# A change to a kernel

A Trainium2 kernel in Tile for eight cores. Each change is traced through the code before it is run; then its result is given, and at the end why.

## The inputs

From the reference program:

~~~python
D_MODEL = 1024
BATCH = 1
SEQ = 2048
DEPTH = 1
D_RNN = D_MODEL
H_R = 16
DH_R = D_RNN // H_R
RG_C = 8.0
CONV_W = 4
D_M = D_MODEL
H_M = 4
DH_M = D_M // H_M
CHUNK = 128
IN_SIZES = [D_RNN, D_RNN, D_M, D_M, D_M, H_M, H_M, D_MODEL, D_MODEL]
D_IN = sum(IN_SIZES)
EPS = 1e-6
kernel_name = "hybrid_rglru_mlstm_gated_block"
_drawn_inputs = setup_float32
def setup_float32(seed: int = 0) -> dict:
    key = jax.random.key(0)
    ks = jax.random.split(key, 24)
    L = DEPTH
    nrm = lambda k, shape, scale: jax.random.normal(k, shape, jnp.float32) * scale
    u = jax.random.uniform(ks[9], (L, D_RNN), jnp.float32, minval=0.9, maxval=0.999)
    s = u ** (1.0 / RG_C)
    rg_lambda = jnp.log(s) - jnp.log1p(-s)
    ml_b_f = jnp.broadcast_to(jnp.linspace(3.0, 6.0, H_M, dtype=jnp.float32), (L, H_M)) + nrm(ks[16], (L, H_M), 0.01)
    return {
        "x": nrm(ks[0], (BATCH, SEQ, D_MODEL), 1.0),
        "g_pre": 1.0 + nrm(ks[1], (L, D_MODEL), 0.05),
        "w_in": nrm(ks[2], (L, D_MODEL, D_IN), D_MODEL ** -0.5),
        "rg_conv_w": nrm(ks[3], (L, CONV_W, D_RNN), CONV_W ** -0.5),
        "rg_conv_b": nrm(ks[4], (L, D_RNN), 0.02),
        "rg_w_a": nrm(ks[5], (L, H_R, DH_R, DH_R), DH_R ** -0.5),
        "rg_b_a": nrm(ks[6], (L, D_RNN), 0.02),
        "rg_w_x": nrm(ks[7], (L, H_R, DH_R, DH_R), DH_R ** -0.5),
        "rg_b_x": nrm(ks[8], (L, D_RNN), 0.02),
        "rg_lambda": rg_lambda,
        "ml_conv_w": nrm(ks[10], (L, CONV_W, D_M), CONV_W ** -0.5),
        "ml_conv_b": nrm(ks[11], (L, D_M), 0.02),
        "ml_w_q": nrm(ks[12], (L, H_M, DH_M, DH_M), DH_M ** -0.5),
        "ml_w_k": nrm(ks[13], (L, H_M, DH_M, DH_M), DH_M ** -0.5),
        "ml_w_v": nrm(ks[14], (L, H_M, DH_M, DH_M), DH_M ** -0.5),
        "ml_b_i": nrm(ks[15], (L, H_M), 0.1),
        "ml_b_f": ml_b_f,
        "ml_norm_g": 1.0 + nrm(ks[17], (L, D_M), 0.05),
        "ml_skip": 1.0 + nrm(ks[18], (L, D_M), 0.05),
        "w_branch_r": nrm(ks[19], (L, D_RNN, D_MODEL), D_RNN ** -0.5),
        "w_branch_m": nrm(ks[20], (L, D_M, D_MODEL), D_M ** -0.5),
        "w_out": nrm(ks[21], (L, D_MODEL, D_MODEL), D_MODEL ** -0.5),
        "g_post": 1.0 + nrm(ks[22], (L, D_MODEL), 0.05),
    }
def setup_float32(seed=0):
    import zlib
    import numpy as np
    out = dict(_drawn_inputs(seed))
    spreads = {}
    factors = {'rg_b_a': 54.384,
     'rg_b_x': 48.522,
     'ml_conv_b': 3.142,
     'ml_b_i': 64.0,
     'ml_skip': 3.763,
     'ml_norm_g': 4.118}
    for name, (base, spread) in spreads.items():
        noise = np.random.default_rng([zlib.crc32(name.encode()), seed]).standard_normal(out[name].shape)
        drawn = base * np.exp(spread * noise) if base else spread * noise
        out[name] = __import__('jax').numpy.asarray(drawn.astype(out[name].dtype))
    for name, factor in factors.items():
        out[name] = (out[name] * factor).astype(out[name].dtype)
    return out
def setup_inputs():
    return {k: jnp.asarray(v).astype(jnp.bfloat16) for k, v in setup_float32(0).items()}
~~~

## The kernel

This version passes the check below. Lines that stand in the diff are not repeated here, as marked.

~~~python
# ... lines 1 to 4 stand in the diff
def input_shard_spec():
    vec = (None, HEADS)
    return {
        "rg_conv_w": (None, None, HEADS),
        "rg_conv_b": vec,
        "rg_w_a": (None, HEADS, None, None),
        "rg_b_a": vec,
        "rg_w_x": (None, HEADS, None, None),
        "rg_b_x": vec,
        "rg_lambda": vec,
        "ml_conv_w": (None, None, HEADS),
        "ml_conv_b": vec,
        "ml_w_q": (None, HEADS, None, None),
        "ml_w_k": (None, HEADS, None, None),
        "ml_w_v": (None, HEADS, None, None),
        "ml_norm_g": vec,
        "ml_skip": vec,
    }
EPS = 1e-6
G8 = [list(range(8))]
def kernel(tc, ins, outs):
    nc = tc.nc
    bf, f32 = mybir.dt.bfloat16, mybir.dt.float32
    ACT = mybir.ActivationFunctionType
    OP = mybir.AluOpType
    AX = mybir.AxisListType
    out = outs[0]
    pid = nc.partition_id()
    half = pid // 4
    head = pid % 4
    eye = np.eye(128, dtype=np.float32)
    tri = np.triu(np.ones((128, 128), np.float32))
    cons_np = np.concatenate([eye, tri, np.ones((128, 128), np.float32)], axis=1)
    fl = np.zeros((8, 128, 8), np.float32)
    for r in range(8):
# ... lines 40 to 94 stand in the diff
            nc.sync.dma_start(out=w_qkv[n][:], in_=ins[n][0, 0, :, :].rearrange("(k p) e -> p k e", p=128))
# ... lines 96 to 156 stand in the diff
                nc.vector.tensor_scalar(xs[:n, :], src, rs[:n, :], scale_extra, OP.mult, OP.mult)
            tp = pt.tile([128, 8, 128], bf, name="tp", tag="tr")
# ... lines 159 to 168 stand in the diff
                nc.tensor.matmul(p[:], lhsT=w[:, k, mt * 128:(mt + 1) * 128], rhs=xT[:, k, nh * 512:(nh + 1) * 512], start=(k == 0), stop=(k == 7))
            return p
        def proj_halo(w, dst):
            for mt in range(2):
# ... lines 173 to 214 stand in the diff
        nc.scalar.activation(lab[:], lab[:], ACT.Exp, scale=-1.0)
        lln = wk.tile([128, 10], f32, name="lln", tag="lln", bufs=1)
        nc.scalar.activation(lln[:], lab[:], ACT.Ln, bias=1.0)
        nc.vector.tensor_scalar(lf[:], lf[:], 0.0, None, OP.min)
        nc.vector.tensor_tensor(lf[:], lf[:], lln[:], OP.subtract)
        s4 = T([128, 3, 2], f32, "s4")
        for j, m in enumerate((4.0, 8.0, -4.0)):
            nc.vector.tensor_scalar(s4[:, j, :], lf[:, 8:10], m, None, OP.mult)
        fp = mmps()
        nc.tensor.matmul(fp[:, 0:8], lhsT=tri_f, rhs=lf[:, 0:8], start=True, stop=True)
        nc.tensor.matmul(fp[:, 8:16], lhsT=ones_f, rhs=lf[:, 0:8], start=True, stop=True)
        fs = T([128, 16], f32, "fs")
        nc.vector.tensor_copy(fs[:], fp[:, 0:16])
        cum = T([128, 8], f32, "cum")
        nc.vector.tensor_tensor_scan(cum[:], fs[:, 8:16], nbig[:].to_broadcast([128, 8]), 0.0, OP.add, OP.max)
        F = T([128, 8], f32, "F")
        nc.vector.tensor_tensor(F[:], cum[:], fs[:, 8:16], OP.subtract)
# ... lines 232 to 242 stand in the diff
        nc.vector.tensor_tensor(sc[:, 0:1], cum[:, 7:8], L[:, 1023:1024], OP.add)
        nc.vector.tensor_scalar(sc[:, 1:2], L[:, 1023:1024], 0.0, cum[:, 7:8], OP.max, OP.add)
        scr = T([128, 8, 2], f32, "scr")
        with tc.collective(replica_groups=G8, shared_outs=[scr[:]], sems=1) as cc:
            n = cc.remote_dma_broadcast_einops(scr[:], sc[:], remote_sem=cc.sems[0], repeat="R p f -> S p R f")
            cc.wait_inc(cc.sems[0], n, acquire=[scr[:]])
        wg = T([128, 8], f32, "wg")
        nc.vector.tensor_tensor(wg[:], g[:], Lend[:], OP.subtract)
        nc.scalar.activation(wg[:], wg[:], ACT.Exp, bias=l64[:])
# ... lines 252 to 259 stand in the diff
                p = mmps()
                for wi in range(4):
                    nc.tensor.matmul(p[:], lhsT=dg_m[:, mt, wi, :], rhs=mx[:, mt, nh * 512 + wi:nh * 512 + wi + 512], start=(wi == 0), stop=False)
                nc.tensor.matmul(p[:], lhsT=cbr[:, mt * 128:(mt + 1) * 128], rhs=onesr[:], start=False, stop=True)
                th = wk.tile([128, 512], bf, name="thc", tag="thc")
                nc.scalar.activation(th[:], p[:], ACT.Tanh, scale=0.5)
                nc.vector.scalar_tensor_tensor(c2[:, mt, nh * 512:(nh + 1) * 512], th[:], 1.0, p[:], OP.add, OP.mult)
        rx = proj_conv_in(w_rx, "rx")
        rg2 = T([128, 4, 2, 1024], bf, "rg2", "b16b")
        u, iu, hs = rg2[:, 0], rg2[:, 1], rg2[:, 2]
        y_r = rg2[:, 3].rearrange("p m (s j) -> p (m s j)", j=128).rearrange("p (s m j) -> p s m j", s=8, m=2)
        rg1 = T([128, 4, 2, 1024], bf, "rg1", "b16c")
        aa = rg1[:, 0:2].rearrange("p a m j -> p (a m j)").bitcast(f32).rearrange("p (m j) -> p m j", m=2)
        b2, sz_r = rg1[:, 2], rg1[:, 3]
        for nh in range(2):
            for mt in range(2):
# ... lines 276 to 287 stand in the diff
            for k in range(2):
# ... lines 289 to 331 stand in the diff
            n = cc.remote_dma_broadcast_einops(hrv[:], hend[:], remote_sem=cc.sems[0], repeat="R p f -> S p R f")
            cc.wait_inc(cc.sems[0], n, acquire=[hrv[:]])
        def zgate(w, s):
            for nh in range(2):
                for mt in range(2):
                    p = proj(w, nh, mt)
                    th = wk.tile([128, 512], bf, name="thz", tag="thc")
# ... lines 339 to 359 stand in the diff
        enm = T([128, 8], f32, "enm")
        nc.vector.tensor_scalar(enm[:], lt[:, 0:8], sin[:, 1:2], None, OP.max)
        nc.vector.tensor_tensor(enm[:], enm[:], F[:], OP.add)
        nc.scalar.activation(enm[:], enm[:], ACT.Exp, scale=-1.0)
        nc.vector.tensor_scalar(L[:], L[:], sin[:, 1:2], None, OP.max)
        M = L
# ... lines 366 to 379 stand in the diff
        q2 = T([128, 2, 1024], bf, "q2")
        for nh in range(2):
            sl = slice(nh * 512, (nh + 1) * 512)
            for mt in range(2):
                p = mmps()
                for k in range(2):
                    nc.tensor.matmul(p[:], lhsT=w_qkv["ml_w_k"][:, k, mt * 128:(mt + 1) * 128], rhs=c2[:, k, sl], start=(k == 0), stop=(k == 1))
                nc.scalar.mul(kT[:, mt, sl], p[:], 1.0 / 64)
                p = mmps()
                for k in range(2):
                    nc.tensor.matmul(p[:], lhsT=w_qkv["ml_w_q"][:, k, mt * 128:(mt + 1) * 128], rhs=c2[:, k, sl], start=(k == 0), stop=(k == 1))
# ... lines 391 to 396 stand in the diff
        rd = T([128, 8], f32, "rd")
        y_m = T([128, 8, 2, 128], bf, "y_m", "c2")
# ... lines 399 to 406 stand in the diff
            p = mmps()
            for cc_ in range(4):
                c = hf * 4 + cc_
                cs = slice(c * 128, (c + 1) * 128)
# ... lines 411 to 416 stand in the diff
                p = mmps()
                nc.tensor.matmul(p[:, 0:257], lhsT=PT[:, c, :], rhs=va[:, c, :], start=True, stop=False)
                if c:
                    for d in range(2):
# ... lines 421 to 430 stand in the diff
            hsl = slice(hf * 4, hf * 4 + 4)
            nc.vector.reciprocal(rd[:, hsl], rd[:, hsl])
            rstd = wk.tile([128, 4], f32, name="rstd", tag="rstd")
            nc.vector.tensor_tensor(rstd[:], rd[:, hsl], rd[:, hsl], OP.mult)
            nc.vector.tensor_tensor(rstd[:], rstd[:], mv[:, hsl, 1], OP.mult)
            nc.vector.tensor_scalar(rstd[:], rstd[:], 4.0 * EPS, None, OP.add)
            nc.gpsimd.tensor_tensor(rstd[:], rstd[:], mhalf[:], OP.pow)
            nc.vector.tensor_tensor(rstd[:], rstd[:], rd[:, hsl], OP.mult)
# ... lines 439 to 479 stand in the diff
            for e in range(2):
                for d in range(8):
                    nc.tensor.matmul(pq[e][:], lhsT=yT[:, d, t * 128:(t + 1) * 128], rhs=w_out[:, d, e * 512:(e + 1) * 512], start=(d == 0), stop=(d == 7))
                jk = wk.tile([128, 512], bf, name="jk", tag="t512")
# ... lines 484 to 498 stand in the diff
~~~

## The check

Each version is built for the chip and then run in the instruction-level simulator with its race detector on. The run must end, and the outputs must be finite and agree with the reference within bounds. A version can fail by a data race, a semaphore race, a deadlock, NaN or inf, wrong values, a read of memory that it has not written, or a refusal by the build. The simulator fills memory that was never written with NaN and refuses most reads of bytes that still belong to an earlier tile. Tile gives a tile its slot at its first write; tiles of one tag take their slots in the order in which the code first writes them, while other ready work may be reordered; a deadlock over slots is found when the kernel is built.

## Change 1, to the kernel above

~~~diff
--- before.py
+++ after.py
@@ -1,4 +1,6 @@
+import contextlib
 import math
+import ml_dtypes
 import numpy as np
 from concourse import bass, mybir
 HEADS = ("core_b", "hbm")
@@ -40,55 +42,65 @@
         fl[r, :, 0] = r // 4
         fl[r, :, 1 + r % 4] = 1.0
     cons_d = nc.inline_tensor(cons_np, name="cons_tab")
+    consb_d = nc.inline_tensor(np.concatenate([eye, tri], axis=1).astype(ml_dtypes.bfloat16), name="consb_tab")
     flag_d = nc.inline_tensor(fl.reshape(8 * 128, 8), name="flag_tab")
     x = ins["x"]
     w_in = ins["w_in"]
     def wseg(off, n):
         return w_in[0, :, bass.ds(off, n)].rearrange("(k p) c -> p k c", p=128)
-    import contextlib
     with contextlib.ExitStack() as es:
         P = es.enter_context(tc.sbuf_pool(name="per", bufs=1))
         wk = es.enter_context(tc.sbuf_pool(name="wk", bufs=2))
         ps = es.enter_context(tc.psum_pool(name="ps", bufs=4))
+        pf = es.enter_context(tc.psum_pool(name="pf", bufs=2))
         pt = es.enter_context(tc.psum_pool(name="pt", bufs=2))
-        pst = es.enter_context(tc.psum_pool(name="pst", bufs=1))
         def T(shape, dt, name, tag=None):
             return P.tile(shape, dt, name=name, tag=tag or name)
         def mmps(name="mm"):
             return ps.tile([128, 512], f32, name=name, tag="mm")
-        xts = []
-        for i in range(8):
-            xt = wk.tile([128, 1024], bf, name="xt", tag="xt", bufs=3)
-            nc.sync.dma_start(out=xt[:], in_=x[0, bass.ds(half * 1024 + i * 128, 128), :])
-            xts.append(xt)
-            if i == 0:
-                cons = T([128, 384], f32, "cons")
-                nc.sync.dma_start(out=cons[:], in_=cons_d[:, :])
-                flag = T([128, 8], f32, "flag")
-                nc.sync.dma_start(out=flag[:], in_=flag_d[bass.ds(pid * 128, 128), :])
-                prow = T([16, 256], bf, "prow")
-                for r, n in enumerate(["rg_conv_b", "rg_b_a", "rg_b_x", "rg_lambda", "ml_conv_b", "ml_norm_g", "ml_skip"]):
-                    nc.gpsimd.dma_start(out=prow[8 + r:9 + r, :], in_=ins[n][:, :])
-                nc.gpsimd.dma_start(out=prow[0:4, :], in_=ins["rg_conv_w"][0, :, :])
-                nc.gpsimd.dma_start(out=prow[4:8, :], in_=ins["ml_conv_w"][0, :, :])
-                nc.gpsimd.dma_start(out=prow[15:16, :], in_=ins["ml_skip"][:, :])
-                grow = T([8, 128], bf, "grow")
-                nc.gpsimd.dma_start(out=grow[:], in_=ins["g_pre"][0, :].rearrange("(k p) -> k p", p=128))
-            if i == 2:
-                xh = wk.tile([128, 1024], bf, name="xh", tag="xt", bufs=3)
-                nc.sync.dma_start(out=xh[0:16, :], in_=x[0, bass.ds(half * 1008, 16), :])
-            if i == 3:
-                w_mx = T([128, 8, 256], bf, "w_mx", "wA")
-                nc.sync.dma_start(out=w_mx[:], in_=wseg(2048 + head * 256, 256))
+        def flps(name="fl"):
+            return pf.tile([128, 512], f32, name=name, tag="fl")
+        consb = T([128, 256], bf, "consb")
+        nc.scalar.dma_start(out=consb[:], in_=consb_d[:, :])
+        idb, trib = consb[:, 0:128], consb[:, 128:256]
+        grow = T([8, 128], bf, "grow")
+        nc.scalar.dma_start(out=grow[:], in_=ins["g_pre"][0, :].rearrange("(k p) -> k p", p=128))
+        w_if8 = T([128, 8, 8], bf, "w_if8")
+        nc.scalar.dma_start(out=w_if8[:], in_=w_in[0, :, 5120:5128].rearrange("(k p) c -> p k c", p=128))
+        xall = T([128, 8, 1024], bf, "xall", "b16c")
+        xh = T([16, 1024], bf, "xh")
+        flag = T([128, 8], f32, "flag")
         w_o = T([128, 8, 258], bf, "w_o", "wB")
+        w_mx = T([128, 8, 256], bf, "w_mx", "wA")
+        w_rx = T([128, 8, 256], bf, "w_rx", "wC")
+        def load_x(i):
+            nc.sync.dma_start(out=xall[:, i, :], in_=x[0, bass.ds(half * 1024 + i * 128, 128), :])
+        load_x(0)
+        load_x(1)
+        nc.sync.dma_start(out=flag[:], in_=flag_d[bass.ds(pid * 128, 128), :])
         nc.sync.dma_start(out=w_o[:, :, 0:256], in_=wseg(4096 + head * 256, 256))
-        w_if8 = T([128, 8, 8], bf, "w_if8")
-        nc.sync.dma_start(out=w_if8[:], in_=w_in[0, :, 5120:5128].rearrange("(k p) c -> p k c", p=128))
+        load_x(2)
+        load_x(3)
+        nc.sync.dma_start(out=w_mx[:], in_=wseg(2048 + head * 256, 256))
+        load_x(4)
+        nc.sync.dma_start(out=xh[:], in_=x[0, bass.ds(half * 1008, 16), :])
+        load_x(5)
+        load_x(6)
+        load_x(7)
+        cons = T([128, 384], f32, "cons")
+        nc.sync.dma_start(out=cons[:], in_=cons_d[:, :])
+        nc.sync.dma_start(out=w_rx[:], in_=wseg(head * 256, 256))
+        prow = T([16, 256], bf, "prow")
         bif8 = T([128, 2, 4], bf, "bif8")
+        nc.gpsimd.dma_start(out=prow[4:8, :], in_=ins["ml_conv_w"][0, :, :])
+        nc.gpsimd.dma_start(out=prow[0:4, :], in_=ins["rg_conv_w"][0, :, :])
+        for r, n in enumerate(["rg_conv_b", "rg_b_a", "rg_b_x", "rg_lambda", "ml_conv_b", "ml_norm_g", "ml_skip"]):
+            nc.gpsimd.dma_start(out=prow[8 + r:9 + r, :], in_=ins[n][:, :])
+        nc.gpsimd.dma_start(out=prow[15:16, :], in_=ins["ml_skip"][:, :])
         nc.gpsimd.dma_start(out=bif8[:, 0, :], in_=ins["ml_b_i"][0, :].partition_broadcast(128))
         nc.gpsimd.dma_start(out=bif8[:, 1, :], in_=ins["ml_b_f"][0, :].partition_broadcast(128))
-        w_rx = T([128, 8, 256], bf, "w_rx", "wC")
-        nc.sync.dma_start(out=w_rx[:], in_=wseg(head * 256, 256))
+        cbr = T([1, 256], bf, "cbr")
+        nc.gpsimd.dma_start(out=cbr[:], in_=ins["ml_conv_b"][:, :])
         w_qkv = {}
         for n in ("ml_w_k", "ml_w_v", "ml_w_q"):
             w_qkv[n] = T([128, 2, 256], bf, n)
@@ -96,61 +108,50 @@
         w_ga = T([128, 2, 2, 128], bf, "w_ga")
         nc.gpsimd.memset(w_ga[:], 0.0)
         for g, n in enumerate(("rg_w_a", "rg_w_x")):
-            for mt in range(2):
-                for b in range(2):
-                    nc.sync.dma_start(out=w_ga[b * 64:(b + 1) * 64, g, mt, b * 64:(b + 1) * 64], in_=ins[n][0, mt * 2 + b, :, :])
-        w_rz = T([128, 8, 256], bf, "w_rz", "wA")
-        nc.sync.dma_start(out=w_rz[:], in_=wseg(1024 + head * 256, 256))
-        w_mz = T([128, 8, 256], bf, "w_mz", "wB")
-        nc.sync.dma_start(out=w_mz[:], in_=wseg(3072 + head * 256, 256))
+            for b in range(2):
+                nc.sync.dma_start(out=w_ga[b * 64:(b + 1) * 64, g, :, b * 64:(b + 1) * 64], in_=ins[n][0, b::2, :, :].rearrange("m i j -> i m j"))
         xo = T([128, 2, 1024], bf, "xo")
         for t in range(2):
             nc.sync.dma_start(out=xo[:, t, :], in_=x[0, bass.ds(t * 1024 + pid * 128, 128), :])
-        w_g = P.tile([128, 8, 2048], bf, name="w_g", tag="big")
-        for k in range(0, 8, 2):
-            nc.sync.dma_start(out=w_g[:, k:k + 2, :], in_=w_in[0, k * 128:(k + 2) * 128, 5128:7176].rearrange("(k p) c -> p k c", p=128))
+        w_rz = T([128, 8, 256], bf, "w_rz", "wA")
+        nc.sync.dma_start(out=w_rz[:], in_=wseg(1024 + head * 256, 256))
+        w_g = []
+        for gi in range(2):
+            w = T([128, 8, 1024], bf, "w_g%d" % gi, "big%d" % gi)
+            for k in range(0, 8, 4):
+                nc.sync.dma_start(out=w[:, k:k + 4, :], in_=w_in[0, k * 128:(k + 4) * 128, 5128 + gi * 1024:6152 + gi * 1024].rearrange("(k p) c -> p k c", p=128))
+            w_g.append(w)
+        w_mz = T([128, 8, 256], bf, "w_mz", "wB")
+        nc.sync.dma_start(out=w_mz[:], in_=wseg(3072 + head * 256, 256))
+        gpost = T([128, 1024], bf, "gpost")
+        nc.sync.dma_start(out=gpost[:], in_=ins["g_post"][0, :].partition_broadcast(128))
         def load_big(n, tag):
             w = T([128, 8, 1024], bf, n, tag)
             for k in range(0, 8, 4):
                 nc.sync.dma_start(out=w[:, k:k + 4, :], in_=ins[n][0, k * 128:(k + 4) * 128, :].rearrange("(k p) c -> p k c", p=128))
             return w
-        gpost = T([128, 1024], bf, "gpost")
-        nc.sync.dma_start(out=gpost[:], in_=ins["g_post"][0, :].partition_broadcast(128))
         idf, tri_f, ones_f = cons[:, 0:128], cons[:, 128:256], cons[:, 256:384]
-        idb = T([128, 128], bf, "idb")
-        nc.vector.tensor_copy(idb[:], idf)
-        trib = T([128, 128], bf, "trib")
-        nc.vector.tensor_copy(trib[:], tri_f)
-        epsb = T([128, 1], f32, "epsb")
-        nc.vector.memset(epsb[:], EPS)
         l64 = T([128, 1], f32, "l64")
         nc.vector.memset(l64[:], -math.log(64.0))
         nbig = T([128, 1], f32, "nbig")
-        nc.gpsimd.memset(nbig[:], -1e30)
+        nc.vector.memset(nbig[:], -1e30)
         onesr = T([1, 512], bf, "onesr")
         nc.vector.memset(onesr[:], 1.0)
-        pp = pt.tile([128, 64], bf, name="pp", tag="tr")
-        for mt in range(2):
-            nc.tensor.transpose(out=pp[:, mt * 16:(mt + 1) * 16], in_=prow[:, mt * 128:(mt + 1) * 128], identity=idb[0:16, 0:16])
-        nc.tensor.transpose(out=pp[:, 32:40], in_=grow[:], identity=idb[0:8, 0:8])
-        par = T([128, 40], f32, "par")
-        nc.vector.tensor_copy(par[:], pp[:, 0:40])
-        parv = par[:, 0:32].rearrange("p (m r) -> p m r", m=2)
-        gcol = par[:, 32:40]
-        def pv(mt, r):
-            return par[:, mt * 16 + r:mt * 16 + r + 1]
-        NT = 8
+        mhalf = T([128, 4], f32, "mhalf")
+        nc.vector.memset(mhalf[:], -0.5)
+        gt = pt.tile([128, 8], bf, name="gt", tag="tr")
+        nc.tensor.transpose(out=gt[:], in_=grow[:], identity=idb[0:8, 0:8])
+        gcol = T([128, 8], f32, "gcol")
+        nc.vector.tensor_copy(gcol[:], gt[:])
         xT = T([128, 8, 1024], bf, "xT", "b16a")
         xTh = T([128, 8, 3], bf, "xTh")
         xTo = T([128, 8, 256], bf, "xTo")
         def norm_T(src, n, dst, scale_extra=None, cols=slice(0, 128)):
             ss = wk.tile([128, 1], f32, name="ss", tag="ss", bufs=4)
-            xs = wk.tile([128, 1024], bf, name="xs", tag="xs", bufs=2)
-            nc.scalar.activation(xs[:n, :], src, ACT.Square, accum_out=ss[:n, :])
-            sd = wk.tile([128, 1], f32, name="sd", tag="sd", bufs=4)
-            nc.scalar.activation(sd[:n, :], ss[:n, :], ACT.Sqrt, bias=epsb[:n, :], scale=1.0 / 1024)
+            xs = wk.tile([128, 1024], bf, name="xs", tag="xs", bufs=3)
+            nc.scalar.activation(xs[:n, :], src, ACT.Square, scale=1.0 / 32, accum_out=ss[:n, :])
             rs = wk.tile([128, 1], f32, name="rs", tag="rs", bufs=4)
-            nc.vector.reciprocal(rs[:n, :], sd[:n, :])
+            nc.gpsimd.scalar_tensor_tensor(rs[:n, :], ss[:n, :], EPS, mhalf[:n, 0:1], OP.add, OP.pow)
             if scale_extra is None:
                 nc.vector.tensor_scalar(xs[:n, :], src, rs[:n, :], None, OP.mult)
             else:
@@ -159,10 +160,34 @@
             for k in range(8):
                 nc.tensor.transpose(out=tp[:, k, 0:n], in_=xs[:n, k * 128:(k + 1) * 128], identity=idb[:n, :n])
             w = cols.stop - cols.start
-            nc.vector.tensor_tensor(dst, tp[:, :, cols], gcol.unsqueeze(2).to_broadcast([128, 8, w]), OP.mult)
-        for i in range(NT):
-            norm_T(xts[i][:], 128, xT[:, :, i * 128:(i + 1) * 128])
-        norm_T(xh[0:16, :], 16, xTh[:], scale_extra=flag[0:16, 0:1], cols=slice(13, 16))
+            nc.vector.tensor_tensor(dst, tp[:, :, cols], gcol[:].unsqueeze(2).to_broadcast([128, 8, w]), OP.mult)
+        wsel = wk.tile([128, 8, 2, 4], f32, name="wsel", tag="wsel", bufs=1)
+        bif = T([128, 2], f32, "bif")
+        to = T([128, 8, 256], bf, "to")
+        pre = T([128, 2, 8], f32, "pre")
+        def ogate(i):
+            p = mmps()
+            for k in range(8):
+                nc.tensor.matmul(p[:, 0:258], lhsT=xT[:, k, i * 128:(i + 1) * 128], rhs=w_o[:, k, :], start=(k == 0), stop=(k == 7))
+            nc.scalar.activation(to[:, i, :], p[:, 0:256], ACT.Tanh, scale=0.5)
+            nc.vector.tensor_copy(pre[:, :, i], p[:, 256:258])
+        for i in range(8):
+            norm_T(xall[:, i, :], 128, xT[:, :, i * 128:(i + 1) * 128])
+            if i == 0:
+                nc.vector.tensor_tensor(wsel[:].rearrange("p k t h -> p (k t) h"), w_if8[:].rearrange("p k (t h) -> p (k t) h", t=2), flag[:, 1:5].unsqueeze(1).to_broadcast([128, 16, 4]), OP.mult)
+                with nc.allow_low_precision(reason="one-hot selection"):
+                    nc.vector.tensor_reduce(w_o[:, :, 256:258], wsel[:], AX.X, OP.add)
+            ogate(i)
+            if i == 3:
+                norm_T(xh[:], 16, xTh[:], scale_extra=flag[0:16, 0:1], cols=slice(13, 16))
+        pp = pt.tile([128, 32], bf, name="pp", tag="tr")
+        for mt in range(2):
+            nc.tensor.transpose(out=pp[:, mt * 16:(mt + 1) * 16], in_=prow[:, mt * 128:(mt + 1) * 128], identity=idb[0:16, 0:16])
+        par = T([128, 32], f32, "par")
+        nc.vector.tensor_copy(par[:], pp[:])
+        parv = par[:].rearrange("p (m r) -> p m r", m=2)
+        def pv(mt, r):
+            return par[:, mt * 16 + r:mt * 16 + r + 1]
         def proj(w, nh, mt):
             p = mmps()
             for k in range(8):
@@ -173,42 +198,30 @@
                 p = mmps()
                 for k in range(8):
                     nc.tensor.matmul(p[:, 0:3], lhsT=w[:, k, mt * 128:(mt + 1) * 128], rhs=xTh[:, k, :], start=(k == 0), stop=(k == 7))
-                nc.scalar.copy(dst[:, mt, 0:3], p[:, 0:3])
+                nc.vector.tensor_copy(dst[:, mt, 0:3], p[:, 0:3])
         def proj_conv_in(w, name):
             d = T([128, 2, 1028], bf, name, name)
             for nh in range(2):
                 for mt in range(2):
                     p = proj(w, nh, mt)
                     nc.scalar.copy(d[:, mt, 3 + nh * 512:3 + (nh + 1) * 512], p[:])
-            proj_halo(w, d)
+                if nh == 0:
+                    proj_halo(w, d)
             return d
         def diags(row, name):
             dg = T([128, 2, 4, 128], bf, name, name)
             for mt in range(2):
                 for wi in range(4):
-                    nc.vector.tensor_scalar(dg[:, mt, wi, :], idb[:], pv(mt, row + wi), None, OP.mult)
+                    nc.gpsimd.tensor_scalar(dg[:, mt, wi, :], idb, pv(mt, row + wi), None, OP.mult)
             return dg
         dg_m = diags(4, "dg_m")
         dg_r = diags(0, "dg_r")
-        mx = proj_conv_in(w_mx, "mx")
-        wsel = wk.tile([128, 8, 2, 4], f32, name="wsel", tag="wsel", bufs=1)
-        nc.vector.tensor_tensor(wsel[:].rearrange("p k t h -> p (k t) h"), w_if8[:].rearrange("p k (t h) -> p (k t) h", t=2), flag[:, 1:5].unsqueeze(1).to_broadcast([128, 16, 4]), OP.mult)
-        with nc.allow_low_precision(reason="one-hot selection"):
-            nc.vector.tensor_reduce(w_o[:, :, 256:258], wsel[:], AX.X, OP.add)
         bsel = wk.tile([128, 2, 4], f32, name="bsel", tag="bsel", bufs=1)
         nc.vector.tensor_tensor(bsel[:], bif8[:], flag[:, 1:5].unsqueeze(1).to_broadcast([128, 2, 4]), OP.mult)
-        bif = T([128, 2], f32, "bif")
         nc.vector.tensor_reduce(bif[:], bsel[:], AX.X, OP.add)
-        to = T([128, 8, 256], bf, "to")
-        pre = T([128, 2, 8], f32, "pre")
-        for i in range(8):
-            p = mmps()
-            for k in range(8):
-                nc.tensor.matmul(p[:, 0:258], lhsT=xT[:, k, i * 128:(i + 1) * 128], rhs=w_o[:, k, :], start=(k == 0), stop=(k == 7))
-            nc.scalar.activation(to[:, i, :], p[:, 0:256], ACT.Tanh, scale=0.5)
-            nc.vector.tensor_tensor(pre[:, :, i], p[:, 256:258], bif[:], OP.add)
+        nc.vector.tensor_scalar(pre[:, 0, :], pre[:, 0, :], bif[:, 0:1], None, OP.add)
         lf = T([128, 10], f32, "lf")
-        nc.vector.tensor_copy(lf[:, 0:8], pre[:, 1, :])
+        nc.vector.tensor_scalar(lf[:, 0:8], pre[:, 1, :], bif[:, 1:2], None, OP.add)
         nc.vector.tensor_copy(lf[:, 8:10], parv[:, :, 11])
         lab = wk.tile([128, 10], f32, name="lab", tag="lab", bufs=1)
         nc.scalar.activation(lab[:], lf[:], ACT.Abs)
@@ -232,11 +245,12 @@
         nc.vector.tensor_tensor(F[:], F[:], fs[:, 0:8], OP.add)
         g = T([128, 8], f32, "g")
         nc.vector.tensor_tensor(g[:], pre[:, 0, :], F[:], OP.subtract)
-        gb = pst.tile([128, 1024], f32, name="gb", tag="st")
-        for c in range(8):
-            nc.tensor.matmul(gb[:, c * 128:(c + 1) * 128], lhsT=g[:, c:c + 1].to_broadcast([128, 128]), rhs=idf, start=True, stop=True)
         L = T([128, 1024], f32, "L")
-        nc.vector.tensor_tensor_scan(L[:], gb[:], nbig[:].to_broadcast([128, 1024]), -1e30, OP.max, OP.max)
+        for nh in range(2):
+            gb = mmps("gb")
+            for c in range(4):
+                nc.tensor.matmul(gb[:, c * 128:(c + 1) * 128], lhsT=g[:, nh * 4 + c:nh * 4 + c + 1].to_broadcast([128, 128]), rhs=idf, start=True, stop=True)
+            nc.vector.tensor_tensor_scan(L[:, nh * 512:(nh + 1) * 512], gb[:], nbig[:].to_broadcast([128, 512]), -1e30 if nh == 0 else L[:, 511:512], OP.max, OP.max)
         Lend = T([128, 8], f32, "Lend")
         nc.vector.tensor_copy(Lend[:], L[:].rearrange("p (c j) -> p c j", j=128)[:, :, 127])
         sc = T([128, 2], f32, "sc")
@@ -252,8 +266,7 @@
         dec = T([128, 8], f32, "dec")
         nc.vector.tensor_tensor(dec[:, 1:8], Lend[:, 0:7], Lend[:, 1:8], OP.subtract)
         nc.scalar.activation(dec[:, 1:8], dec[:, 1:8], ACT.Exp)
-        cbr = T([1, 256], bf, "cbr")
-        nc.gpsimd.dma_start(out=cbr[:], in_=ins["ml_conv_b"][:, :])
+        mx = proj_conv_in(w_mx, "mx")
         c2 = T([128, 2, 1024], bf, "c2", "c2")
         for nh in range(2):
             for mt in range(2):
@@ -276,12 +289,12 @@
                 p = mmps()
                 for wi in range(4):
                     nc.tensor.matmul(p[:], lhsT=dg_r[:, mt, wi, :], rhs=rx[:, mt, nh * 512 + wi:nh * 512 + wi + 512], start=(wi == 0), stop=(wi == 3))
-                nc.scalar.activation(u[:, mt, nh * 512:(nh + 1) * 512], p[:], ACT.Identity, bias=pv(mt, 8))
+                nc.vector.tensor_scalar(u[:, mt, nh * 512:(nh + 1) * 512], p[:], pv(mt, 8), None, OP.add)
         kw = T([128, 8, 256], bf, "kw", "kw")
         va = T([128, 8, 257], bf, "va")
         nc.gpsimd.memset(va[:, :, 256:257], 1.0)
         Cst = T([128, 8, 2, 257], bf, "Cst")
-        for c in range(8):
+        def state(c):
             pk = mmps()
             for k in range(2):
                 nc.tensor.matmul(pk[:, 0:256], lhsT=c2[:, k, c * 128:(c + 1) * 128], rhs=w_qkv["ml_w_k"][:, k, :], start=(k == 0), stop=(k == 1))
@@ -289,43 +302,46 @@
                 nc.tensor.matmul(pk[:, 256:512], lhsT=mx[:, k, 3 + c * 128:3 + (c + 1) * 128], rhs=w_qkv["ml_w_v"][:, k, :], start=(k == 0), stop=(k == 1))
             nc.vector.tensor_scalar(kw[:, c, :], pk[:, 0:256], wg[:, c:c + 1], None, OP.mult)
             nc.scalar.copy(va[:, c, 0:256], pk[:, 256:512])
-            st = pst.tile([128, 2, 512], f32, name="st", tag="st")
             for d in range(2):
-                nc.tensor.matmul(st[:, d, 0:257], lhsT=kw[:, c, d * 128:(d + 1) * 128], rhs=va[:, c, :], start=True, stop=True)
-            if c == 0:
-                nc.vector.tensor_copy(Cst[:, 0, :, :], st[:, :, 0:257])
-            else:
-                nc.vector.scalar_tensor_tensor(Cst[:, c, :, :], Cst[:, c - 1, :, :], dec[:, c:c + 1], st[:, :, 0:257], OP.mult, OP.add)
+                st = mmps("st")
+                nc.tensor.matmul(st[:, 0:257], lhsT=kw[:, c, d * 128:(d + 1) * 128], rhs=va[:, c, :], start=True, stop=True)
+                if c == 0:
+                    nc.vector.tensor_copy(Cst[:, 0, d, :], st[:, 0:257])
+                else:
+                    nc.vector.scalar_tensor_tensor(Cst[:, c, d, :], Cst[:, c - 1, d, :], dec[:, c:c + 1], st[:, 0:257], OP.mult, OP.add)
+        hba = T([128, 2, 2], f32, "hba")
+        nc.vector.tensor_scalar(hba[:], parv[:, :, 9:11], 0.5, None, OP.mult)
+        def rg_gate(mt, nh):
+            sl = slice(nh * 512, (nh + 1) * 512)
+            pa = mmps()
+            nc.tensor.matmul(pa[:], lhsT=w_ga[:, 0, mt, :], rhs=u[:, mt, sl], start=True, stop=True)
+            px = mmps()
+            nc.tensor.matmul(px[:], lhsT=w_ga[:, 1, mt, :], rhs=u[:, mt, sl], start=True, stop=True)
+            tr = wk.tile([128, 512], f32, name="tr", tag="trr")
+            nc.scalar.activation(tr[:], pa[:], ACT.Tanh, bias=hba[:, mt, 0:1], scale=0.5)
+            nc.scalar.activation(px[:], px[:], ACT.Tanh, bias=hba[:, mt, 1:2], scale=0.5)
+            nc.scalar.activation(pa[:], tr[:], ACT.Tanh, bias=s4[:, 2, mt:mt + 1], scale=s4[:, 2, mt:mt + 1])
+            nc.scalar.activation(aa[:, mt, sl], tr[:], ACT.Exp, bias=s4[:, 0, mt:mt + 1], scale=s4[:, 0, mt:mt + 1])
+            a2 = wk.tile([128, 512], bf, name="a2", tag="a2")
+            nc.scalar.activation(a2[:], tr[:], ACT.Exp, bias=s4[:, 1, mt:mt + 1], scale=s4[:, 1, mt:mt + 1])
+            nc.vector.scalar_tensor_tensor(iu[:, mt, sl], px[:], 1.0, u[:, mt, sl], OP.add, OP.mult)
+            nc.vector.scalar_tensor_tensor(b2[:, mt, sl], a2[:], 1.0, pa[:], OP.add, OP.mult)
+        for mt in range(2):
+            for nh in range(2):
+                rg_gate(mt, nh)
+                state(4 * mt + 2 * nh)
+                state(4 * mt + 2 * nh + 1)
         Crv = T([128, 8, 514], bf, "Crv", "Crv")
         with tc.collective(replica_groups=G8, shared_outs=[Crv[:]], sems=1) as cc:
             n = cc.remote_dma_broadcast_einops(Crv[:], Cst[:, 7, :, :].rearrange("p d e -> p (d e)"), remote_sem=cc.sems[0], repeat="R p f -> S p R f")
             cc.wait_inc(cc.sems[0], n, acquire=[Crv[:]])
-        hba = T([128, 2, 2], f32, "hba")
-        nc.vector.tensor_scalar(hba[:], parv[:, :, 9:11], 0.5, None, OP.mult)
-        for mt in range(2):
-            for nh in range(2):
-                sl = slice(nh * 512, (nh + 1) * 512)
-                pa = mmps()
-                nc.tensor.matmul(pa[:], lhsT=w_ga[:, 0, mt, :], rhs=u[:, mt, sl], start=True, stop=True)
-                px = mmps()
-                nc.tensor.matmul(px[:], lhsT=w_ga[:, 1, mt, :], rhs=u[:, mt, sl], start=True, stop=True)
-                tr = wk.tile([128, 512], f32, name="tr", tag="trr")
-                nc.scalar.activation(tr[:], pa[:], ACT.Tanh, bias=hba[:, mt, 0:1], scale=0.5)
-                nc.scalar.activation(px[:], px[:], ACT.Tanh, bias=hba[:, mt, 1:2], scale=0.5)
-                nc.scalar.activation(pa[:], tr[:], ACT.Tanh, bias=s4[:, 2, mt:mt + 1], scale=s4[:, 2, mt:mt + 1])
-                nc.scalar.activation(aa[:, mt, sl], tr[:], ACT.Exp, bias=s4[:, 0, mt:mt + 1], scale=s4[:, 0, mt:mt + 1])
-                a2 = wk.tile([128, 512], bf, name="a2", tag="a2")
-                nc.scalar.activation(a2[:], tr[:], ACT.Exp, bias=s4[:, 1, mt:mt + 1], scale=s4[:, 1, mt:mt + 1])
-                nc.vector.scalar_tensor_tensor(iu[:, mt, sl], px[:], 1.0, u[:, mt, sl], OP.add, OP.mult)
-                nc.vector.scalar_tensor_tensor(b2[:, mt, sl], a2[:], 1.0, pa[:], OP.add, OP.mult)
         for mt in range(2):
             nc.scalar.activation(b2[:, mt, :], b2[:, mt, :], ACT.Sqrt, scale=0.25)
             nc.vector.tensor_tensor(iu[:, mt, :], b2[:, mt, :], iu[:, mt, :], OP.mult)
         bb = iu
         hend = T([128, 2], f32, "hend")
         for mt in range(2):
-            hl = hs[:, mt, :]
-            nc.vector.tensor_tensor_scan(hl, aa[:, mt, :], bb[:, mt, :], 0.0, OP.mult, OP.add)
+            nc.vector.tensor_tensor_scan(hs[:, mt, :], aa[:, mt, :], bb[:, mt, :], 0.0, OP.mult, OP.add)
             nc.vector.tensor_copy(hend[:, mt:mt + 1], hs[:, mt, 1023:1024])
         hrv = T([128, 8, 2], f32, "hrv")
         with tc.collective(replica_groups=G8, shared_outs=[hrv[:]], sems=1) as cc:
@@ -339,21 +355,11 @@
                     nc.scalar.activation(th[:], p[:], ACT.Tanh, scale=0.5)
                     nc.vector.scalar_tensor_tensor(s[:, mt, nh * 512:(nh + 1) * 512], th[:], 1.0, p[:], OP.add, OP.mult)
         zgate(w_rz, sz_r)
-        hin = T([128, 2], f32, "hin")
-        nc.vector.tensor_scalar(hin[:], hrv[:, bass.ds(head, 1), :].rearrange("p a b -> p (a b)"), flag[:, 0:1], None, OP.mult)
-        for mt in range(2):
-            nc.vector.tensor_tensor_scan(hs[:, mt, :], aa[:, mt, :], bb[:, mt, :], hin[:, mt:mt + 1], OP.mult, OP.add)
-            nc.vector.tensor_tensor(y_r[:, :, mt, :], hs[:, mt, :].rearrange("p (s j) -> p s j", j=128), sz_r[:, mt, :].rearrange("p (s j) -> p s j", j=128), OP.mult)
-        ya = T([128, 2, 8, 2, 128], bf, "ya")
-        with tc.collective(replica_groups=G8, shared_outs=[ya[:]], sems=1) as cc:
-            n = cc.remote_dma_broadcast_einops(ya[:, 0, :, :, :].rearrange("p s m j -> p s (m j)"), y_r.rearrange("p s m j -> p s (m j)"), remote_sem=cc.sems[0], rearrange="R p S f -> S p R f")
-            cc.wait_inc(cc.sems[0], n, acquire=[ya[:, 0, :, :, :]])
         sz_m = T([128, 2, 1024], bf, "sz_m", "mx")
         zgate(w_mz, sz_m)
+        w_br_r = load_big("w_branch_r", "b16a")
         sin = T([128, 2], f32, "sin")
         nc.vector.tensor_scalar(sin[:], scr[:, bass.ds(head, 1), :].rearrange("p a b -> p (a b)"), flag[:, 0:1], None, OP.mult)
-        Cin = T([128, 2, 257], bf, "Cin")
-        nc.vector.tensor_scalar(Cin[:].rearrange("p d e -> p (d e)"), Crv[:, bass.ds(head, 1), :].rearrange("p a b -> p (a b)"), flag[:, 0:1], None, OP.mult)
         lt = mmps()
         for c in range(8):
             nc.tensor.matmul(lt[:, c:c + 1], lhsT=L[0:1, c * 128:(c + 1) * 128], rhs=ones_f[0:1, 0:1], start=True, stop=True)
@@ -366,14 +372,14 @@
         W = T([128, 8, 128], bf, "W", "dg_m")
         EE = T([128, 2, 1024], bf, "EE", "kw")
         E1, E2 = EE[:, 0], EE[:, 1]
-        nc.gpsimd.memset(E1[:, 0:128], 0.0)
+        nc.vector.memset(E1[:, 0:128], 0.0)
         for c in range(8):
             cs = slice(c * 128, (c + 1) * 128)
             nc.scalar.activation(W[:, c, :], M[:, cs], ACT.Exp, bias=g[:, c:c + 1], scale=-1.0)
             if c:
                 nc.scalar.activation(E1[:, cs], M[:, cs], ACT.Exp, bias=Lend[:, c - 1:c], scale=-1.0)
         nc.scalar.activation(E2, M[:], ACT.Exp, bias=sin[:, 0:1], scale=-1.0)
-        nc.vector.tensor_tensor(W[:], W[:], trib[:].unsqueeze(1).to_broadcast([128, 8, 128]), OP.min)
+        nc.vector.tensor_tensor(W[:], W[:], trib.unsqueeze(1).to_broadcast([128, 8, 128]), OP.min)
         kT = T([128, 2, 1024], bf, "kT")
         qT = T([128, 2, 1024], bf, "qT")
         q1 = T([128, 2, 1024], bf, "q1")
@@ -391,6 +397,19 @@
                 nc.scalar.copy(qT[:, mt, sl], p[:])
                 nc.vector.tensor_tensor(q1[:, mt, sl], p[:], E1[:, sl], OP.mult)
                 nc.vector.tensor_tensor(q2[:, mt, sl], p[:], E2[:, sl], OP.mult)
+        hin = T([128, 2], f32, "hin")
+        nc.vector.tensor_scalar(hin[:], hrv[:, bass.ds(head, 1), :].rearrange("p a b -> p (a b)"), flag[:, 0:1], None, OP.mult)
+        for mt in range(2):
+            nc.vector.tensor_tensor_scan(hs[:, mt, :], aa[:, mt, :], bb[:, mt, :], hin[:, mt:mt + 1], OP.mult, OP.add)
+            nc.vector.tensor_tensor(y_r[:, :, mt, :], hs[:, mt, :].rearrange("p (s j) -> p s j", j=128), sz_r[:, mt, :].rearrange("p (s j) -> p s j", j=128), OP.mult)
+        ya_r = T([128, 8, 2, 128], bf, "ya_r")
+        with tc.collective(replica_groups=G8, shared_outs=[ya_r[:]], sems=1) as cc:
+            n = cc.remote_dma_broadcast_einops(ya_r[:].rearrange("p s m j -> p s (m j)"), y_r.rearrange("p s m j -> p s (m j)"), remote_sem=cc.sems[0], rearrange="R p S f -> S p R f")
+            cc.wait_inc(cc.sems[0], n, acquire=[ya_r[:]])
+        w_br_m = load_big("w_branch_m", "b16c")
+        w_out = load_big("w_out", "b16b")
+        Cin = T([128, 2, 257], bf, "Cin")
+        nc.vector.tensor_scalar(Cin[:].rearrange("p d e -> p (d e)"), Crv[:, bass.ds(head, 1), :].rearrange("p a b -> p (a b)"), flag[:, 0:1], None, OP.mult)
         PT = T([128, 8, 128], bf, "PT", "dg_r")
         z = to
         mv = T([128, 8, 2], f32, "mv")
@@ -399,8 +418,6 @@
         skc = T([128, 2, 1024], bf, "skc", "rx")
         hsk = T([128, 2], f32, "hsk")
         nc.vector.tensor_scalar(hsk[:], parv[:, :, 14], 0.5, None, OP.mult)
-        mhalf = T([128, 4], f32, "mhalf")
-        nc.vector.memset(mhalf[:], -0.5)
         for mt in range(2):
             nc.vector.tensor_scalar(skc[:, mt, :], c2[:, mt, :], hsk[:, mt:mt + 1], None, OP.mult)
         for hf in range(2):
@@ -411,6 +428,7 @@
                 for k in range(2):
                     nc.tensor.matmul(p[:, cc_ * 128:(cc_ + 1) * 128], lhsT=kT[:, k, cs], rhs=qT[:, k, cs], start=(k == 0), stop=(k == 1))
             nc.vector.tensor_tensor(PT[:, hf * 4:(hf + 1) * 4, :].rearrange("p c j -> p (c j)"), W[:, hf * 4:(hf + 1) * 4, :].rearrange("p c j -> p (c j)"), p[:], OP.mult)
+        for hf in range(2):
             for cc_ in range(4):
                 c = hf * 4 + cc_
                 cs = slice(c * 128, (c + 1) * 128)
@@ -421,10 +439,10 @@
                         nc.tensor.matmul(p[:, 0:257], lhsT=q1[:, d, cs], rhs=Cst[:, c - 1, d, :], start=False, stop=False)
                 for d in range(2):
                     nc.tensor.matmul(p[:, 0:257], lhsT=q2[:, d, cs], rhs=Cin[:, d, :], start=False, stop=(d == 1))
+                nc.vector.scalar_tensor_tensor(z[:, c, :], to[:, c, :], 1.0, p[:, 0:256], OP.add, OP.mult)
                 dm = wk.tile([128, 1], f32, name="dm", tag="dm")
                 nc.vector.tensor_scalar(dm[:], p[:, 256:257], enm[:, c:c + 1], None, OP.max)
                 nc.vector.scalar_tensor_tensor(rd[:, c:c + 1], p[:, 256:257], -1.0, dm[:], OP.mult, OP.max)
-                nc.vector.scalar_tensor_tensor(z[:, c, :], to[:, c, :], 1.0, p[:, 0:256], OP.add, OP.mult)
                 bs = wk.tile([128, 6], f32, name="bs", tag="bs")
                 nc.vector.bn_stats(bs[:], z[:, c, :])
                 nc.vector.bn_aggr(mv[:, c, :], bs[:])
@@ -439,41 +457,48 @@
             tps = [pt.tile([128, 512], bf, name="htp%d" % m, tag="tr") for m in range(2)]
             for cc_ in range(4):
                 c = hf * 4 + cc_
-                hn = wk.tile([128, 256], bf, name="hn", tag="hn")
+                hn = wk.tile([128, 256], bf, name="hn", tag="hn", bufs=4)
                 nc.vector.tensor_scalar(hn[:], z[:, c, :], mv[:, c, 0:1], rstd[:, cc_:cc_ + 1], OP.subtract, OP.mult)
                 for mt in range(2):
-                    nc.tensor.transpose(out=tps[mt][:, cc_ * 128:(cc_ + 1) * 128], in_=hn[:, mt * 128:(mt + 1) * 128], identity=idb[:])
+                    nc.tensor.transpose(out=tps[mt][:, cc_ * 128:(cc_ + 1) * 128], in_=hn[:, mt * 128:(mt + 1) * 128], identity=idb)
             for mt in range(2):
                 sl = slice(hf * 512, (hf + 1) * 512)
                 ym1 = wk.tile([128, 512], bf, name="ym1", tag="t512")
                 nc.vector.scalar_tensor_tensor(ym1[:], tps[mt][:], pv(mt, 13), skc[:, mt, sl], OP.mult, OP.add)
                 nc.vector.tensor_tensor(y_m[:, hsl, mt, :], ym1[:].rearrange("p (s j) -> p s j", j=128), sz_m[:, mt, sl].rearrange("p (s j) -> p s j", j=128), OP.mult)
-        with tc.collective(replica_groups=G8, shared_outs=[ya[:]], sems=1) as cc:
-            n = cc.remote_dma_broadcast_einops(ya[:, 1, :, :, :].rearrange("p s m j -> p s (m j)"), y_m[:].rearrange("p s m j -> p s (m j)"), remote_sem=cc.sems[0], rearrange="R p S f -> S p R f")
-            cc.wait_inc(cc.sems[0], n, acquire=[ya[:, 1, :, :, :]])
+        ya_m = T([128, 8, 2, 128], bf, "ya_m")
+        with tc.collective(replica_groups=G8, shared_outs=[ya_m[:]], sems=1) as cc:
+            n = cc.remote_dma_broadcast_einops(ya_m[:].rearrange("p s m j -> p s (m j)"), y_m[:].rearrange("p s m j -> p s (m j)"), remote_sem=cc.sems[0], rearrange="R p S f -> S p R f")
+            cc.wait_inc(cc.sems[0], n, acquire=[ya_m[:]])
         for t in range(2):
             norm_T(xo[:, t, :], 128, xTo[:, :, t * 128:(t + 1) * 128])
-        tg = T([128, 8, 2, 256], bf, "tg", "Crv")
-        for d in range(8):
-            p = mmps()
-            for gi in range(2):
-                for k in range(8):
-                    nc.tensor.matmul(p[:, gi * 256:(gi + 1) * 256], lhsT=w_g[:, k, gi * 1024 + d * 128:gi * 1024 + (d + 1) * 128], rhs=xTo[:, k, :], start=(k == 0), stop=(k == 7))
-            nc.scalar.activation(tg[:, d, :, :].rearrange("p a b -> p (a b)"), p[:], ACT.Tanh, scale=0.5)
-        w_br = [load_big("w_branch_r", "b16b"), load_big("w_branch_m", "b16a")]
-        w_out = load_big("w_out", "b16c")
+        tg = T([128, 2, 8, 256], bf, "tg")
+        for gi in range(2):
+            for d2 in range(4):
+                p = flps()
+                for dd in range(2):
+                    d = d2 * 2 + dd
+                    for k in range(8):
+                        nc.tensor.matmul(p[:, dd * 256:(dd + 1) * 256], lhsT=w_g[gi][:, k, d * 128:(d + 1) * 128], rhs=xTo[:, k, :], start=(k == 0), stop=(k == 7))
+                nc.scalar.activation(tg[:, gi, d2 * 2:d2 * 2 + 2, :].rearrange("p a b -> p (a b)"), p[:], ACT.Tanh, scale=0.5)
         yT = T([128, 8, 256], bf, "yT", "wC")
-        for d in range(8):
-            p = mmps()
-            for gi in range(2):
-                for kk in range(8):
-                    h_, m_ = kk // 2, kk % 2
-                    nc.tensor.matmul(p[:, gi * 256:(gi + 1) * 256], lhsT=w_br[gi][:, kk, d * 128:(d + 1) * 128], rhs=ya[:, gi, h_::4, m_, :], start=(kk == 0), stop=(kk == 7))
-            yg = wk.tile([128, 512], bf, name="yg", tag="t512")
-            nc.vector.scalar_tensor_tensor(yg[:], tg[:, d, :, :].rearrange("p a b -> p (a b)"), 1.0, p[:], OP.add, OP.mult)
-            nc.vector.tensor_tensor(yT[:, d, :], yg[:, 0:256], yg[:, 256:512], OP.add)
+        for gi, (w, ya) in enumerate(((w_br_r, ya_r), (w_br_m, ya_m))):
+            for d2 in range(4):
+                p = flps() if gi == 0 else mmps()
+                for dd in range(2):
+                    d = d2 * 2 + dd
+                    for kk in range(8):
+                        h_, m_ = kk // 2, kk % 2
+                        nc.tensor.matmul(p[:, dd * 256:(dd + 1) * 256], lhsT=w[:, kk, d * 128:(d + 1) * 128], rhs=ya[:, h_::4, m_, :], start=(kk == 0), stop=(kk == 7))
+                tgs = tg[:, gi, d2 * 2:d2 * 2 + 2, :].rearrange("p a b -> p (a b)")
+                yts = yT[:, d2 * 2:d2 * 2 + 2, :].rearrange("p a b -> p (a b)")
+                if gi == 0:
+                    nc.vector.scalar_tensor_tensor(yts, tgs, 1.0, p[:], OP.add, OP.mult)
+                else:
+                    yg = wk.tile([128, 512], bf, name="yg", tag="t512")
+                    nc.vector.scalar_tensor_tensor(yg[:], tgs, 1.0, p[:], OP.add, OP.mult)
+                    nc.vector.tensor_tensor(yts, yts, yg[:], OP.add)
         fin = T([128, 2, 1024], bf, "fin", "wA")
-        frv = P.tile([128, 2, 8, 1024], bf, name="frv", tag="big")
         for t in range(2):
             pq = [mmps(), mmps()]
             s2 = wk.tile([128, 2], f32, name="s2", tag="s2")
@@ -484,15 +509,15 @@
                 nc.scalar.activation(jk[:], pq[e][:], ACT.Square, accum_out=s2[:, e:e + 1])
             r2 = wk.tile([128, 1], f32, name="r2", tag="r2")
             nc.vector.tensor_tensor(r2[:], s2[:, 0:1], s2[:, 1:2], OP.add)
-            nc.vector.tensor_scalar(r2[:], r2[:], 1.0 / (1024 * 16), EPS, OP.mult, OP.add)
+            nc.vector.tensor_scalar(r2[:], r2[:], 1.0 / 1024, 16.0 * EPS, OP.mult, OP.add)
             nc.gpsimd.tensor_tensor(r2[:], r2[:], mhalf[:, 0:1], OP.pow)
-            nc.vector.tensor_scalar(r2[:], r2[:], 0.25, None, OP.mult)
+            frv = T([128, 8, 1024], bf, "frv%d" % t, "big%d" % t)
             for e in range(2):
                 es_ = slice(e * 512, (e + 1) * 512)
                 on = wk.tile([128, 512], bf, name="on", tag="t512")
                 nc.vector.scalar_tensor_tensor(on[:], pq[e][:], r2[:], gpost[:, es_], OP.mult, OP.mult)
                 nc.vector.tensor_tensor(fin[:, t, es_], on[:], xo[:, t, es_], OP.add)
             with tc.collective(replica_groups=G8, shared_outs=[frv[:]], sems=1) as cc:
-                n = cc.remote_dma_broadcast_einops(frv[:, t, :, :], fin[:, t, :], remote_sem=cc.sems[0], repeat="R p f -> S p R f")
-                cc.wait_inc(cc.sems[0], n, acquire=[frv[:, t, :, :]])
-            nc.sync.dma_start(out=out[0, t * 1024:(t + 1) * 1024, :].rearrange("(r p) f -> p r f", p=128), in_=frv[:, t, :, :])
+                n = cc.remote_dma_broadcast_einops(frv[:], fin[:, t, :], remote_sem=cc.sems[0], repeat="R p f -> S p R f")
+                cc.wait_inc(cc.sems[0], n, acquire=[frv[:]])
+            nc.sync.dma_start(out=out[0, t * 1024:(t + 1) * 1024, :].rearrange("(r p) f -> p r f", p=128), in_=frv[:])
~~~

### Trace

1. Hunks in order.
   - Imports: `contextlib` moves to the top and `ml_dtypes` is added.
   - Constants: a bf16 inline table `consb_d` is added. Pool `pst` (one slot of two banks) goes and `pf` (two slots, tag `fl`) comes.
   - Loads: `xall` (tag `b16c`) replaces the rotating `xt` tiles. `xh` is its own [16,1024] tile. `consb`, `grow` and `w_if8` load on the scalar queue, and `cbr` loads early.
   - `w_ga` takes four DMAs instead of eight. `w_g` becomes two tiles, tags `big0` and `big1`.
   - `norm_T`: the square is scaled by 1/32, a GpSimd add-and-pow replaces sqrt and reciprocal, and `xs` has `bufs=3`.
   - `ogate` is interleaved with the norms. `gcol` and `par` are split. The diagonals move to GpSimd.
   - `gb` is cut into two one-bank halves. `mx` is projected later. `state(c)` uses `mmps`, interleaved with `rg_gate`.
   - The final RG scan, `ya_r`, the weight loads and `Cin` move. `ya` splits into `ya_r` and `ya_m`.
   - `hn` gets `bufs=4`. `tg` gets its own tag instead of `Crv`. `yT` accumulates over `gi`. `frv` splits by `t`. The post-norm constant is folded.

2. PSUM. `ps` has 4 slots of 512 fp32, 4 banks. `pf` has 2. In `pt` the largest tile is [128,8,128] bf16, 2048 bytes, so 2 banks. The total is 8 of 8. The old total was 4 + 2 + 2 for the `pst` tile of 4096 bytes. This closes.

3. Norm. `ACT.Square, scale=1.0 / 32` sums x²/1024, the mean. Then (ss + EPS)^-0.5 has `mhalf[:n, 0:1]` as its second tensor. `mhalf` is written by `nc.vector.memset(mhalf[:], -0.5)` before the first norm. All operands are in SBUF, so the rule in the Trainium skill's PSUM page against GpSimd touching PSUM is kept. `OP.pow` on GpSimd already appears in `rstd`. Whether the three-operand form exists on GpSimd the Trainium skill does not say.

4. `ogate`, trips 0, 3 and 7. Does it read unwritten columns of `w_o`? At i = 0 the reduce writes `w_o[:, :, 256:258]` before `ogate(0)`, and the DMA writes 0:256. Its inputs `w_if8` and `flag` are loaded earlier in the code. At i = 3 the halo norm reads `xh[:]`, 16 rows, and keeps columns 13 to 15 in `xTh`. At i = 7 the last column of `pre` is written. The bias, formerly inside the loop, is added by `pre[:, 0, :]` with `bif[:, 0:1]` and into `lf[:, 0:8]` with `bif[:, 1:2]`. The values agree.

5. Removed names. `epsb`, `xts`, `NT` and `par[:, 32:40]` have no remaining reader. `idb` and `trib` are now views, and their uses drop `[:]` or index directly. `gcol` is written from `gt` before the first norm.

6. `gb`. Half 0 uses g columns 0 to 3 with initial -1e30. Half 1 uses columns 4 to 7 with initial `L[:, 511:512]`, which the first scan wrote. The running maximum continues, and each [128,512] half is one bank.

7. Shared tags: does a new tile wait on an access that comes later in the code?
   - `b16c`: `xall` is last read by norm 7. `rg1` is last read by the `y_r` products. Then `w_br_m` is loaded. In order.
   - `b16b`: `rg2` is last read as the source of the `ya_r` broadcast, and `w_out` follows.
   - `b16a`: `xT` is last read by `zgate(w_mz, sz_m)`, and `w_br_r` follows.
   - `wA`: `w_mx`, then `w_rz`, then `fin`. The `w_rz` load waits for the later `mx` projection. That projection needs `w_mx` and `xT`, none of which comes from `w_rz`, so no cycle shows, given that Tile may reorder ready work.
   - `big0` and `big1`: the `w_g` tiles end with the `tg` matmuls, and `frv` follows.

8. State. c runs 0, 1 after gate (0,0), up to 6, 7 after gate (1,1). At c = 1, `Cst[:, 0, d, :]` already exists; at c = 7, `Cst[:, 6]` does. `dec[:, c:c + 1]` covers 1 to 7. `pk`, `st` and the gate's `pa` and `px` are at most four live slots, and each has its readers right behind it.

9. Tail. `tg[:, gi, 2*d2:2*d2+2]` is 512 contiguous columns, matching `p[:]`. `yT` is written at gi = 0 and added to at gi = 1. For the post-norm, the old 0.25·(s/16384 + EPS)^-0.5 equals (s/1024 + 16·EPS)^-0.5. The values agree.

10. SBUF space. Several tiles grow, so the total per partition is formed, padded to 32 bytes. Pool `per`, large tiles:
    - three `b16*` tags 49152, `big0` and `big1` 32768: 81920.
    - `wA` 4096, `wB` 4128, `wC` 4096: 94240.
    - `consb` 512, `grow` 256, `w_if8` 128, `xh` 2048: 97184. The allocator reserves the bytes of `xh` on all partitions although it has 16 rows.
    - `cons` 1536, `prow` 512, `cbr` 512, three `w_qkv` 3072, `w_ga` 1024, `xo` 4096, `gpost` 2048, `onesr` 1024: 111008.
    - `xTo` 4096, `to` 4096, `dg_m` and `dg_r` 4096, `mx` and `rx` 8256: 131552.
    - `L` 4096, `c2` 4096, `kw` 4096, `va` 4128, `Cst` 8224, `Crv` 8224: 164416.
    - `kT`, `qT`, `q1`, `q2` 16384, `ya_r` and `ya_m` 8192, `Cin` 1056, `tg` 8192: 198240.
    - thirty small tiles (`flag`, `par`, `mv`, `scr` and the like): 1280, giving 199520.

11. Pool `wk`: `xs` 3 × 2048 = 6144, `ss` and `rs` 256, `wsel` 256, `bsel` 32, `lab` and `lln` 128, `thc` 2048, `trr` 4096, `a2` 2048, `rstd`, `dm` and `bs` 192, `hn` 4 × 512 = 2048, `t512` 2048, `s2` and `r2` 128. The sum is 19424. Both pools stay open for the whole `ExitStack`, so the total is 218944 bytes.

12. Limit. The Trainium skill's SBUF page gives 224 KiB active less a 16 KiB descriptor scratch on trn2, about 208 KiB, which is 212992 bytes. The total is over by about 6,000 bytes.

13. Does the same count agree with the passing code? Going back, remove `xh` 2048, `tg` 8192 (it shared `Crv`), one `xs` slot 2048 and two `hn` slots 1024. Add three `xt` slots 6144, `sd` 128, and 32 for `epsb`; the `par` and `gcol` split cancels, and `idb` plus `trib` equal `consb`. The result is 211936 bytes, under about 212,800 by about 900. The count therefore agrees with a kernel that builds, and the change adds 7008 bytes against a slack of about 1 KiB. No tag sharing visible in the diff recovers it: `xall` uses the already-counted `b16c`, and the split of `big` is neutral.

14. Weighing. Dataflow, slots, PSUM banks and algebra close. The space total is certain on every schedule and is met while the kernel is built, ahead of any run. The remaining doubt is the exact limit, since the page says "about" 208 KiB, and the GpSimd three-operand form, which would also be a refusal. The forecast is a refusal by the build for lack of SBUF space, with `tg` leaving `Crv` as the largest cause.

Verdict before the run: the build refuses it (chance of passing: 27 in 100).

### Result

The version was refused by the build.

~~~text
ValueError: I-209: Engine Pool is invalid for TensorScalarPtr instruction. Must be DVE. A scalar_tensor_tensor runs only on the Vector engine (DVE), and the compiler refuses the program. Use nc.vector.scalar_tensor_tensor
~~~

## Trying a fix

The message refuses a TensorScalarPtr instruction on Pool and says that a scalar_tensor_tensor runs only on DVE. Step 3 left that form open. The change put it in `norm_T`: `nc.gpsimd.scalar_tensor_tensor(rs[:n, :], ss[:n, :], EPS, mhalf[:n, 0:1], OP.add, OP.pow)` replaces the Sqrt and the reciprocal, and all eleven norms of each core build it. No other printed line calls scalar_tensor_tensor on GpSimd. A repair has to form (ss + EPS)^-0.5 from instructions that their engines accept. The passing kernel does this for `rstd`: a Vector tensor_scalar adds the constant and a GpSimd tensor_tensor takes the power. The same pair keeps the power on GpSimd as the change wants, while a bare move to Vector would need `OP.pow` there, which no printed line shows.

~~~diff
--- before.py
+++ after.py
@@ -152,5 +152,6 @@
             nc.scalar.activation(xs[:n, :], src, ACT.Square, scale=1.0 / 32, accum_out=ss[:n, :])
             rs = wk.tile([128, 1], f32, name="rs", tag="rs", bufs=4)
-            nc.gpsimd.scalar_tensor_tensor(rs[:n, :], ss[:n, :], EPS, mhalf[:n, 0:1], OP.add, OP.pow)
+            nc.vector.tensor_scalar(rs[:n, :], ss[:n, :], EPS, None, OP.add)
+            nc.gpsimd.tensor_tensor(rs[:n, :], rs[:n, :], mhalf[:n, 0:1], OP.pow)
             if scale_extra is None:
                 nc.vector.tensor_scalar(xs[:n, :], src, rs[:n, :], None, OP.mult)
~~~

Both forms occur in the passing kernel, and the value is unchanged. `rs` holds both results, so no tile or byte is added. Two faults may have been hidden: the space total of 218944 bytes that the trace counts, and `diags`, whose GpSimd tensor_scalar takes a pointer scalar. The message names only scalar_tensor_tensor, and a compiler refusal likely comes after slots were placed, so a pass is more likely than not. Chance of passing: 73 in 100.

The patched version was refused by the build.

~~~text
ValueError: Not enough space for pool "wk" with 18.96875 kb per partition, max_allocated=0 in MemoryType.SB. There was 13 kb per partition left
Pool allocated at kernel.py:53
~~~

### A second try, on top of the first

The first fault is gone, and one that it hid now shows: the space fault of steps 10 to 12. The 18.96875 kb in the message are the 19424 bytes that step 11 counts for `wk`. The 13 kb left fit the 212992 bytes of step 12 less the 199520 of `per`, which is 13472. If 13 kb is exact, about 6112 bytes are missing. The change set this off where slots grew, most of all at `tg = T([128, 2, 8, 256], bf, "tg")`, 8192 bytes that formerly lay in the 8224 of `Crv`. A repair has to free at least 6112 bytes. Returning `tg` to tag `Crv` frees 8192 in one place, leaving the deeper `xs` and `hn` rotation, the split gathers and the new `tg` layout. `Cin` is the last reader of `Crv` and precedes `tg` in the code.

~~~diff
--- before.py
+++ after.py
@@ -474,5 +474,5 @@
         for t in range(2):
             norm_T(xo[:, t, :], 128, xTo[:, :, t * 128:(t + 1) * 128])
-        tg = T([128, 2, 8, 256], bf, "tg")
+        tg = T([128, 2, 8, 256], bf, "tg", "Crv")
         for gi in range(2):
             for d2 in range(4):
~~~

`per` falls to 191328 bytes, so with `wk` the total is 210752, which leaves 2240 bytes, or 2080 if 13 kb was exact. The first write of `tg` now waits for the read by `Cin`, which waits for the `Crv` count; neither depends on `tg`, so no cycle forms, and the passing kernel shared the same slot. What remains is a race or a deadlock in the reordered parts, which no run has reached yet. Chance of passing: 78 in 100.

The patched version passed the check.

Each repair is borne out by its own run: the Pool message was gone after the first, and the second, which differs from the first by the line of `tg` alone, removed the space refusal. The patched version was not run on a chip. The patch cures both faults. It gives up the separate slot of `tg`, whose first write now waits for `Cin`. The first forecast's "likely comes after slots were placed" is false: the space refusal came only once the form was mended.

## Why change 1 failed

Two rules decide the case. `scalar_tensor_tensor` is accepted on DVE alone, a rule that comes from the build's message. A Pool power on two tensors is a different form, and the kernel before the change used only that one, with a `Sqrt` activation and `nc.vector.reciprocal` in `norm_T`.

The second rule is that pools open together must fit in one partition. Before the change `tg` lay in the slot of `Crv`, which kept the sum under the limit.

On a chip. The build refuses this version, so no program exists and nothing reaches a chip.

The trace in hindsight. The forecast of a refusal was right. The lack of space that step 14 forecast and the GpSimd form that it kept as a doubt were both real faults. The one it ranked first, space, was reported second. The first message names the engine of the form that step 3 had left open.

The counts of steps 10, 11 and 13 hold, and the second message gives the sum of step 11. Step 13 is wrong that no tag sharing visible in the diff recovers the space: `tg` back on `Crv` frees 8192 bytes against an excess of about 6112, and the patched version passed with it. Step 14 calls the limit doubtful; the run shows that about 208 KiB was close enough to decide.

To carry over. When a change moves a fused operation such as `scalar_tensor_tensor` to `nc.gpsimd`, check that this instruction form is allowed on Pool; a two-tensor `pow` already running there does not show it. A build may stop at the first fault it meets, as this one did, so mend a counted space excess as well, even when the message names something else.
